# A change to a kernel

A Trainium2 kernel in Tile. Each change is traced through the code before it is run; then its result is given, and at the end why.

## The inputs

From the reference program:

~~~python
D_MODEL = 1024
BATCH = 1
SEQ = 256
DEPTH = 1
MLSTM_HEADS = 4
MLSTM_HEAD_DIM = 256
MLSTM_WIDTH = MLSTM_HEADS * MLSTM_HEAD_DIM
MLSTM_CONV = 4
MLSTM_CHUNK = 64
MOBA_HEADS = 8
MOBA_HEAD_DIM = 128
MOBA_WIDTH = MOBA_HEADS * MOBA_HEAD_DIM
MOBA_BLOCK = 256
MOBA_TOPK = 3
MOBA_Q_CHUNK = 32
NUM_BUCKETS = 32
REL_MAX_DISTANCE = 128
D_FF = 2816
FFN_CONV = 3
ALPHA = (2 * DEPTH) ** 0.25
BETA = (8 * DEPTH) ** -0.25
LN_EPS = 1e-5
SPLIT_SIZES = (MLSTM_WIDTH, MLSTM_WIDTH, MLSTM_WIDTH, MLSTM_WIDTH,
               MLSTM_HEADS, MLSTM_HEADS,
               MOBA_WIDTH, MOBA_WIDTH, MOBA_WIDTH,
               D_MODEL, D_MODEL)
N_IN = 4 * MLSTM_WIDTH + 2 * MLSTM_HEADS + 3 * MOBA_WIDTH + 2 * D_MODEL
MLSTM_V_START = 2 * MLSTM_WIDTH
MLSTM_F_START = 4 * MLSTM_WIDTH + MLSTM_HEADS
MOBA_V_START = 4 * MLSTM_WIDTH + 2 * MLSTM_HEADS + 2 * MOBA_WIDTH
kernel_name = "hybrid_mlstm_moba_convffn_deepnorm"
~~~

The reference program's inputs, by name, type and shape:

~~~text
x: float32 [1, 256, 1024]
w_in: float32 [1, 1024, 9224]
b_in: float32 [1, 9224]
conv_qk: float32 [1, 4, 2048]
mlstm_norm: float32 [1, 1024]
rel_bias: float32 [32, 8]
w_branch_a: float32 [1, 1024, 1024]
w_branch_b: float32 [1, 1024, 1024]
w_out: float32 [1, 1024, 1024]
ln1_g: float32 [1, 1024]
ln1_b: float32 [1, 1024]
w_up: float32 [1, 1024, 5632]
conv_ffn: float32 [1, 3, 5632]
w_down: float32 [1, 2816, 1024]
ln2_g: float32 [1, 1024]
ln2_b: float32 [1, 1024]
~~~

## The kernel

This version passes the check below. Parts that the changes do not touch are left out, as marked.

~~~python
import math
from contextlib import ExitStack
import numpy as np
import concourse.bass as bass
import concourse.tile as tile
from concourse import mybir
from concourse._compat import with_exitstack
F32 = mybir.dt.float32
F32R = mybir.dt.float32r
BF16 = mybir.dt.bfloat16
AF = mybir.ActivationFunctionType
ALU = mybir.AluOpType
PSUM = bass.MemoryType.PSUM
DRAM = bass.MemoryType.DRAM
P = 128
S = 256
D = 1024
KT = D // P
# ... lines 19 to 21 left out
NB = 32
# ... lines 23 to 25 left out
ATT_SCALE = 128.0 ** -0.5
NEG = -1.0e30
LTOE = 384
WCOLS = KT * 264 + 64
# ... lines 30 to 34 left out
def chunk_order():
# ... lines 36 to 45 left out
    assert sum(k == "up" for k, _ in order) == NF and sum(k == "dn" for k, _ in order) == NF // 2
# ... lines 47 to 55 left out
class Kernel:
    def __init__(self, ctx, tc, wst, wif, xt, x, vec, rows, bif, rel, ident, onehot, out):
        self.ctx, self.tc, self.nc = ctx, tc, tc.nc
        self.wst, self.wif_d, self.xt_d, self.x_d, self.vec_d = wst, wif, xt, x, vec
        self.rows_d, self.bif_d, self.rel_d = rows, bif, rel
        self.ident_d, self.onehot_d, self.out = ident, onehot, out
        self.order = chunk_order()
        self.raw, self.w, self.extra, self.summed = {}, {}, {}, {}
        self.evac, self.side_pe, self.side_elem, self.mixed = {}, {}, {}, {}
# ... lines 65 to 71 left out
    def split_into(self, wh, wl, raw):
        self.nc.scalar.copy(wh, raw)
        self.nc.vector.tensor_sub(wl, raw, wh.bitcast(F32))
    def split(self, s):
        for f in self.split_parts(s):
            f()
    def split_parts(self, s):
# ... lines 79 to 88 left out
        e, z, n, _ = odd(*self.order[s])
# ... lines 90 to 96 left out
            self.summed[self.order[s][1] - (NF // 2 - 3)] = s, raw
        return [lambda c=c: self.split_into(*c) for c in cuts]
    def row_sums(self, n):
        s, raw = self.summed[n]
        for k in range(2):
            self.nc.scalar.activation(self.st[0]["r"], raw[:, k * D:(k + 1) * D], AF.Copy,
                                      accum_out=self.sums[:, n, k, 0:1])
    def split_sums(self, n):
        s, _ = self.summed.pop(n)
        a = self.col(s, D)
        wh, wl = (bass.AP(t.tensor, t.offset + D, [list(t.ap[0]), [a, 2], [1, 2]]) for t in self.w[s])
        self.split_into(wh, wl, self.sums[:, n])
    def col(self, s, c):
        e, z, n, _ = odd(*self.order[s])
        return c + (e if c >= 256 else 0) + (z if c >= 2048 - n else 0)
    def mm3(self, ps, ah, al, bh, bl, start, stop, first=None, only=(0, 1, 2)):
        a = (ah if first is None else first, ah, al)
        b = (bh, bl, bh)
        for i in only:
            self.nc.tensor.matmul(ps, a[i], b[i], start=start and i == 0, stop=stop and i == 2)
    def mm_feat(self, s, ps, xh, xl, mid=None):
        wh, wl = self.w.pop(s)
        _, _, n, first = odd(*self.order[s])
        ks = list(range(KT))
        for i, j in enumerate((1, 0) if first and n == P else (0, 1)):
            if i and mid:
                mid()
            js = ks[-1:] + ks[:-1] if first and 256 - n <= j * P else ks
            for k in js:
                a = self.col(s, k * 256 + j * P)
                self.mm3(ps[:, j, :], wh[:, a:a + P], wl[:, a:a + P], xh[:, k, :], xl[:, k, :], k == js[0],
                         k == js[-1])
    def mm_tok(self, s, ps, xh, xl, toks=(0, 1), kouter=False, ks=range(KT), first=None, only=(0, 1, 2),
               ends=(0, KT - 1)):
        todo = [(k, t) for k in ks for t in toks] if kouter else [(k, t) for t in toks for k in ks]
        for k, t in todo:
            c = slice(t * P, (t + 1) * P)
            a = self.col(s, k * 256)
            wh, wl = (w[:, a:a + 256] for w in self.w[s])
            self.mm3(ps[t], xh[:, k, c], xl[:, k, c], wh, wl, k == ends[0], k == ends[1],
                     first if (k, t) == todo[0] else None, only)
    def ps_main(self, name):
        return self.psum.tile([P, 2, 256], F32, tag="mm", name=name, bufs=3)
    def ps_side(self, shape, name):
        return self.psum.tile(shape, F32, tag="sd", name=name, bufs=5)
    def run(self):
        tc, nc, ctx = self.tc, self.nc, self.ctx
        const = ctx.enter_context(tc.tile_pool(name="const", bufs=1))
        self.stream = ctx.enter_context(tc.tile_pool(name="stream", bufs=3))
        self.psum = ctx.enter_context(tc.tile_pool(name="psum", bufs=1, space=PSUM))
        dram = ctx.enter_context(tc.tile_pool(name="dram", bufs=1, space=DRAM))
        self.const = const
        ctx.enter_context(tc.manual_schedule())
        y_cm = tc.tile_pool(name="y", bufs=1, side="right")
        yp = y_cm.__enter__()
        mix_cm = tc.tile_pool(name="mix", bufs=1)
        mp = mix_cm.__enter__()
        self.yp, self.mp = yp, mp
        pre_cm = tc.tile_pool(name="pre", bufs=1)
        self.xp = xp = pre_cm.__enter__()
        warm = xp.tile([P, 512], BF16, name="warm")
        nc.vector.memset(warm, 0.0)
        wps = self.ps_side([P, 512], "warm_ps")
        for i in range(8):
            nc.tensor.matmul(wps, warm[:, :P], warm, start=True, stop=True)
        xraw = xp.tile([P, KT, S], F32, tag="xraw", name="xraw")
        xth = mp.tile([P, KT, S], F32R, name="xth")
        xtl = mp.tile([P, KT, S], F32R, name="xtl")
        self.xth, self.xtl = xth, xtl
        bo = xp.tile([P, D], F32, name="bo")
        self.bvm = mp.tile([P, D], F32, name="bvm")
# ... lines 168 to 175 stand in the diff
        self.sg = {"ga": sga, "gb": yp.tile([P, KT, S], F32, name="sgb")}
        yah, yal = (yp.tile([P, KT * S + 64], F32R, name=n) for n in ("yah", "yal"))
        self.yah, self.yal = (t[:, 0:KT * S].rearrange("p (k s) -> p k s", k=KT) for t in (yah, yal))
        self.ybh = yp.tile([P, KT, S], F32R, name="ybh")
        self.ybl = yp.tile([P, KT, S], F32R, name="ybl")
        self.sigo = sigo = mp.tile([P, 2, D], F32, name="sigo")
        self.ident, self.vec = ident, vec
        raw = [self.stream.tile([P, 2048], F32, tag="raw", name=f"raw{s}", bufs=3) for s in range(2)]
        raw += [self.sg["gb"].rearrange("p k s -> p (k s)"), sigo.rearrange("p k s -> p (k s)")]
        whl = [tuple(self.stream.tile([P, WCOLS], F32R, tag=n, name=f"{n}{s}", bufs=3) for n in ("wh", "wl"))
               for s in (0, 2, 3)]
        whl.insert(1, tuple(t[:, 24:24 + KT * S] for t in (yah, yal)))
        whl[2], whl[3] = (tuple(t[:, 48:48 + KT * 264] for t in whl[s]) for s in (2, 3))
        brow = sga[0:1, :, :].rearrange("p k s -> p (k s)")
        dma = nc.sync.dma_start
        cut = [(k // 4, slice(k % 4 * 512, k % 4 * 512 + 512)) for k in range(KT)]
        pieces = {0: 1, 1: 1, 2: 1, 3: 1, 4: 2, 6: 2}
        for k, (s, c) in enumerate(cut):
            dma(xraw[:, k], self.xt_d[:, k])
            for t in (2, 3, s) if k < 2 else (2, s, 3):
                if t == s:
                    dma(raw[s][:, c], self.wst[s, :, c])
                elif k in pieces:
                    d = slice(k * 256, (k + pieces[k]) * 256)
                    dma(raw[t][:, d], self.wst[t, :, d])
                if t == 3 and k == 0:
                    nc.gpsimd.dma_start(self.wif, self.wif_d)
            if k == 3:
                dma(brow.rearrange("p (a d) -> p a d", a=2), self.rows_d[0:2, :].unsqueeze(0))
# ... lines 205 to 215 stand in the diff
            if k == 0:
                nc.gpsimd.tensor_copy(self.xfirst, xth[:, 0, 0:P])
            n = pieces.get(k, 0)
            d = slice(k * 256, (k + n) * 256)
            if n:
                self.split_into(whl[2][0][:, d], whl[2][1][:, d], raw[2][:, d])
            if k >= 2:
                self.split_into(whl[s][0][:, c], whl[s][1][:, c], raw[s][:, c])
            if k == 0:
                self.split_into(v3[0][:, :, 256:264], v3[1][:, :, 256:264], self.wif)
            if n:
                self.split_into(*(t[:, k:k + n, 0:256] for t in v3),
# ... lines 228 to 246 stand in the diff
                   for n in ("qm", "km", "kb")}
        self.qb = [mp.tile([P, 2, P], d, name=f"qb{n}") for n, d in (("h", F32R), ("l", F32R), ("f", F32))]
        self.kbf = mp.tile([P, 2, P], F32, name="kbf")
        self.vb = [mp.tile([P, S], d, name=f"vb{n}") for n, d in (("h", F32R), ("l", F32R), ("f", F32))]
        self.vmh = mp.tile([P, 2, 258], F32R, name="vmh")
        self.vml = mp.tile([P, 2, 258], F32R, name="vml")
        for j in range(2):
            g.memset(self.vmh[:, j, 256:258].bitcast(F32), 1.0)
            g.memset(self.vml[:, j, 256:258].bitcast(F32), 0.0)
        self.cbuf = mp.tile([P, 2, S + 3], F32, name="cbuf")
        for j in range(2):
            g.memset(self.cbuf[:, j, 0:3], 0.0)
        self.nM = mp.tile([P, S], F32, name="nM")
        self.nMb = mp.tile([P, S], F32, name="nMb")
        self.toe = mp.tile([P, 2, S], F32, name="toe")
        self.cv = {n: mp.tile([P, 2, S], F32, name="cv" + n) for n in ("qm", "km")}
        self.ones4 = xp.tile([4, 2 * S], F32, name="ones4")
        g.memset(self.ones4[:, 0:S], 1.0)
        g.memset(self.ones4[:, S:2 * S], 0.0)
        self.mhalf = const.tile([P, 2], F32, name="mhalf")
        for j in range(2):
            g.memset(self.mhalf[:, j:j + 1], -0.5)
        N = len(self.order)
        self.start_g = {}
        for s, (kind, i) in enumerate(self.order):
# ... lines 272 to 290 stand in the diff
            if s == 10:
                pre_cm.__exit__(None, None, None)
                self.open_att(att_cm.__enter__())
            if s == first["wa"]:
                self.elem_work(s)
                att_cm.__exit__(None, None, None)
                mix_cm.__exit__(None, None, None)
                self.open_post(post_cm.__enter__())
                mg = mg_cm.__enter__()
                self.mgh = mg.tile([P, KT, S], F32R, name="mgh")
                self.mgl = mg.tile([P, KT, S], F32R, name="mgl")
            if s == first["wo"]:
                self.elem_work(s)
                y_cm.__exit__(None, None, None)
                zp = ahead_cm.__enter__()
                for j in range(2):
                    self.extra[first["up"] + j] = tuple(
                        zp.tile([P, 2112], F32R, name=f"ahead{n}{j}") for n in "hl")
            if s == first["up"]:
                self.elem_work(s)
                mg_cm.__exit__(None, None, None)
                self.fp = ffn_cm.__enter__()
                self.fp.tile([P, 24], F32, name="gap")
            late = s == first["up"]
            self.elem_work(s, [] if late else self.split_parts(s + 2))
            self.load(s + 5)
            if s in (first["wo"], first["wo"] + 1):
                self.split(s + 4)
            getattr(self, "step_" + kind)(s, i)
            for f in self.side_pe.pop(s, []):
                f()
            if late:
                self.split(s + 2)
        self.finish()
        ahead_cm.__exit__(None, None, None)
        ffn_cm.__exit__(None, None, None)
        post_cm.__exit__(None, None, None)
    def elem_work(self, s, split=()):
        work = self.evac.pop(s - 1, [])
        work = (list(work) if isinstance(work, (list, tuple)) else [work]) + self.side_elem.pop(s, [])
        work = self.mixed.pop(s, lambda w: w)(work)
        split = list(split)
        for f in work:
            if f is not None:
                f()
            elif split:
                split.pop(0)()
        for f in split:
            f()
    def open_att(self, ap):
        self.ap = ap
        self.pt = [(ap.tile([P, 2, P], F32R, name=f"pth{i}"), ap.tile([P, 2, P], F32R, name=f"ptl{i}"),
                    ap.tile([P, P], F32, name=f"ptf{i}")) for i in range(2)]
    def backward(self, t):
        return bass.AP(t.tensor, t.offset + S - 1, [list(t.ap[0]), [-1, S]])
    def load_band(self, g):
        t = self.table[2 * g:2 * g + 2, 1:S + 1].unsqueeze(0)
        rows = bass.AP(t.tensor, t.offset, [[1, P], *t.ap[1:]])
        self.nc.gpsimd.dma_start(self.toe, rows)
    def step_o(self, whl, bo):
        nc = self.nc
        mm = nc.tensor.matmul
        banks = [[self.ps_side([P, 512], f"ps_o0{t}") for t in "ab"]]
        banks += [[t.rearrange("p a b -> p (a b)")[:, 0:n] for t in (self.ps_main(f"ps_o{c}a"),
                                                                   self.ps_side([P, 2, 256], f"ps_o{c}b"))]
                  for c, n in ((2, 256), (3, 264))]
        self.psg = banks[2]
        def rows(k):
            a, b = (t[:, k % 4 * 512:k % 4 * 512 + 512] for t in whl[k // 4])
            for i, n in ((1, 256), (2, 264), (0, 0)) if k < 2 else ((1, 256), (0, 0), (2, 264)):
                yield (banks[i], *((t[:, k * n:k * n + n] for t in whl[i + 1]) if i else (a, b)))
        for k in range(KT):
            def go(ps, x, w, start, stop):
                for t in range(2):
                    mm(ps[t], x[:, k, t * P:(t + 1) * P], w, start=start and k == 0, stop=stop and k == KT - 1)
# ... lines 366 to 369 left out
        cols = [slice(0, 512), slice(512, 768), slice(768, D)]
        def add(i, t):
            c = cols[i]
            nc.vector.tensor_add(self.sigo[:, t, c], banks[i][t][:, 0:c.stop - c.start], bo[:, c])
        def sig(i):
            so = self.sigo[:, :, cols[i]]
            nc.scalar.activation(so, so, AF.Sigmoid)
        self.o_sums = [lambda i=i, t=t: add(i, t) for i in (2, 1) for t in range(2)]
        self.evac[3] = [lambda t=t: add(0, t) for t in range(2)] + [None, None]
        self.side_elem.setdefault(5, []).extend([lambda i=i: sig(i) for i in range(3)])
    def step_conv(self, s, n, g):
        nc = self.nc
        ps = self.ps_main(f"ps_{n}{g}")
# ... lines 383 to 386 left out
        vec = self.vec
        def tap(t, j):
            c = V_CQK + t * 16 + ct + j
            return vec[:, c:c + 1]
        def taps():
            for j in range(2):
                nc.scalar.activation(buf[:, j, 3:], ps[:, j, :], AF.Identity, bias=vec[:, vb + j:vb + j + 1])
            for j in range(2):
                nc.scalar.activation(cv[:, j, :], buf[:, j, 3:], AF.Copy, scale=tap(3, j))
            for t in (2, 1, 0):
                for j in range(2):
                    nc.vector.scalar_tensor_tensor(cv[:, j, :], buf[:, j, t:t + S], tap(t, j), cv[:, j, :],
                                                   op0=ALU.mult, op1=ALU.add)
        def act():
            for m in ("qm", "km"):
                nc.scalar.activation(self.cv[m], self.cv[m], AF.Silu)
            for m in ("qm", "km"):
                self.split_into(*self.hl[m], self.cv[m])
        self.evac[s] = [taps, None, None, act] if n == "km" else [taps]
    def step_qm(self, s, g, *a):
        self.step_conv(s, "qm", g)
    def step_km(self, s, g, *a):
        self.step_conv(s, "km", g)
    def step_qb(self, s, g, *a):
        ps = self.ps_main(f"ps_qb{g}")
        self.mm_feat(s, ps, self.xth, self.xtl)
        h, l, f = self.qb
        self.evac[s] = lambda: self.split_heads(ps, V_BQB + 2 * g, slice(P, S), h, l, f)
    def step_kb(self, s, g, *a):
        ps = self.ps_main(f"ps_kb{g}")
        self.mm_feat(s, ps, self.xth, self.xtl)
        h, l = self.hl["kb"]
        self.evac[s] = lambda: self.split_heads(ps, V_BKB + 2 * g, slice(0, S), h, l, self.kbf)
    def split_heads(self, ps, voff, part, h, l, f):
        nc = self.nc
        bias = [self.vec[:, voff + j:voff + j + 1] for j in range(2)]
        for j in range(2):
            nc.scalar.activation(h[:, j, :], ps[:, j, part], AF.Identity, bias=bias[j])
        for j in range(2):
            nc.scalar.activation(f[:, j, :], ps[:, j, 0:P], AF.Identity, bias=bias[j])
        for j in range(2):
            nc.vector.scalar_tensor_tensor(l[:, j, :], ps[:, j, part], bias[j], h[:, j, :].bitcast(F32),
                                           op0=ALU.add, op1=ALU.subtract)
    def step_vm(self, s, g, *a):
        nc = self.nc
        ps = self.ps_main(f"ps_vm{g}")
        self.mm_tok(s, [ps[:, 0, :], ps[:, 1, :]], self.xth, self.xtl, first=self.xfirst)
        tmp = self.mp.tile([P, 2, 256], F32, tag="vtmp", name=f"vtmp{g}")
        def add():
            row = self.bvm[:, g * 256:(g + 1) * 256].unsqueeze(1).to_broadcast([P, 2, 256])
            nc.vector.tensor_add(tmp, ps, row)
        def cut():
            self.split_into(self.vmh[:, :, 0:256], self.vml[:, :, 0:256], tmp)
        self.evac[s] = [add, cut]
    def step_vb(self, s, g, *a):
        nc = self.nc
        ps = self.ps_main(f"ps_vb{g}")
        self.mm_tok(s, [ps[:, 0, :], ps[:, 1, :]], self.xth, self.xtl, first=self.xfirst if g == NG - 1 else None)
        h, l, f = self.vb
        def evac():
            self.split_into(h, l, ps[:, 0, :])
            nc.scalar.copy(f, ps[:, 1, :])
        self.evac[s] = evac
    def step_gate(self, s, n, g, voff):
        nc = self.nc
        ps = self.ps_main(f"ps_{n}{g}")
        self.mm_feat(s, ps, self.xth, self.xtl)
        def evac():
            for j in range(2):
                b = self.vec[:, voff + 2 * g + j:voff + 2 * g + j + 1]
                nc.scalar.activation(self.sg[n][:, 2 * g + j, :], ps[:, j, :], AF.Identity, bias=b)
        self.evac[s] = evac
    def step_ga(self, s, g, *a):
# ... lines 460 to 540 stand in the diff
        st = {}
        b = self.start_g[g]
        def row_m():
            nc.sync.dma_start(self.nMb, self.mrows[g:g + 1, :].to_broadcast([P, S]))
        def pe_s():
            qh, ql = self.hl["qm"]
            kh, kl = self.hl["km"]
            pss = self.ps_side([P, 2, S], f"pss{g}")
            for k in range(2):
                self.mm3(pss[:, 1, :], kh[:, k, 0:P], kl[:, k, 0:P], qh[:, k, :], ql[:, k, :], k == 0, k == 1)
            for k in range(2):
                nc.tensor.matmul(pss[:, 0, P:], self.cv["km"][:, k, P:], self.cv["qm"][:, k, P:],
# ... lines 553 to 560 stand in the diff
            a.activation(wt[:, 1:3, :], psw, AF.Exp, bias=self.gcol[:, 0, g:g + 1])
            nc.gpsimd.affine_select(wt[:, 0:2, :], wt[:, 0:2, :], pattern=[[0, 2], [1, P]], base=0,
                                    channel_multiplier=-1, compare_op=ALU.is_ge, fill=0.0)
            st["wt"] = wt
        def el_s():
            sp = st["wt"]
            src = st["pss"].rearrange("p t c -> p (t c)")[:, P:]
            v.scalar_tensor_tensor(sp.rearrange("p t c -> p (t c)"), src, 1.0 / 16.0,
                                   sp.rearrange("p t c -> p (t c)"), op0=ALU.mult, op1=ALU.mult)
            sph = self.ap.tile([P, 3, P], F32R, tag="sph", name=f"sph{g}")
            spl = self.ap.tile([P, 3, P], F32R, tag="spl", name=f"spl{g}")
            a.copy(sph, sp)
            st["sp"] = (sph, spl)
            st["spf"] = sp
        def el_s2():
            sph, spl = st["sp"]
            v.tensor_sub(spl, st["spf"], sph.bitcast(F32))
        def pe_n():
            sph, spl = st["sp"]
            n0 = self.ps_side([P, 258], f"psn0_{g}")
            n1 = self.ps_side([P, 258], f"psn1_{g}")
            vh, vl = self.vmh, self.vml
            self.mm3(n0, sph[:, 1, :], spl[:, 1, :], vh[:, 0, :], vl[:, 0, :], True, True)
            self.mm3(n1, sph[:, 2, :], spl[:, 2, :], vh[:, 0, :], vl[:, 0, :], True, False)
            self.mm3(n1, sph[:, 0, :], spl[:, 0, :], vh[:, 1, :], vl[:, 1, :], False, True)
            st["n"] = (n0, n1)
        def el_n1():
            mv = self.ap.tile([P, 2, 2], F32, tag="mv", name=f"mv{g}")
            den = self.ap.tile([P, 2], F32, tag="den", name=f"den{g}")
            scl = self.ap.tile([P, 2], F32, tag="scl", name=f"scl{g}")
            yt = self.ap.tile([P, 2, S], F32, tag="yt", name=f"yt{g}")
            bs = self.ap.tile([P, 2, 6], F32, tag="bs", name=f"bs{g}")
            n = st["n"]
            T = range(2)
            for t in T:
                v.bn_stats(bs[:, t, :], n[t][:, 0:S])
            for t in T:
                v.tensor_scalar(den[:, t:t + 1], n[t][:, S:S + 1], -1.0, None, op0=ALU.mult)
            for t in T:
                v.scalar_tensor_tensor(den[:, t:t + 1], n[t][:, S:S + 1], self.floor[:, t, g:g + 1], den[:, t:t + 1],
                                       op0=ALU.max, op1=ALU.max)
            for t in T:
                v.bn_aggr(mv[:, t, :], bs[:, t, :])
            v.reciprocal(den, den)
            st["nn"] = mv, den, scl, yt
        def el_n1b():
            mv, den, scl, yt = st["nn"]
            n = st["n"]
            for t in range(2):
                v.scalar_tensor_tensor(yt[:, t, :], n[t][:, 0:S], mv[:, t, 0:1],
                                       self.sigo[:, t, g * S:(g + 1) * S], op0=ALU.subtract, op1=ALU.mult)
                if t == 0:
                    v.tensor_mul(scl, mv[:, :, 1], den)
            v.tensor_mul(scl, scl, den)
            v.tensor_scalar(scl, scl, EPS, None, op0=ALU.add)
            nc.gpsimd.tensor_tensor(scl, scl, self.mhalf, op=ALU.pow)
            st["yt"], st["scl"], st["den"] = yt, scl, den
        def el_n2():
            yt, scl = st["yt"], st["scl"]
            v.tensor_mul(scl, scl, st["den"])
            for t in range(2):
                a.activation(yt[:, t, :], yt[:, t, :], AF.Copy, scale=scl[:, t:t + 1])
        def pe_y():
            psy = self.ps_side([P, 2, S], f"psy{g}")
            for j in range(2):
                for t in range(2):
                    nc.tensor.transpose(psy[:, j, t * P:(t + 1) * P], st["yt"][:, t, j * P:(j + 1) * P], self.ident)
            st["psy"] = psy
        def el_y():
            for j in range(2):
                c = 2 * g + j
                gain = self.vec[:, V_NORM + c:V_NORM + c + 1]
                a.activation(self.yah[:, c, :], st["psy"][:, j, :], AF.Copy, scale=gain)
                v.scalar_tensor_tensor(self.yal[:, c, :], st["psy"][:, j, :], gain, self.yah[:, c, :].bitcast(F32),
                                       op0=ALU.mult, op1=ALU.subtract)
        def pe_l(i):
            qh, ql, qf = self.qb
            kh, kl = self.hl["kb"]
            ps = self.ps_side([P, 2, S], f"psl{g}_{i}")
# ... lines 640 to 648 left out
        def el_l(i):
# ... lines 650 to 654 left out
            toe = self.backward(self.toe[:, i, :])
            seg = ((lg[:, 0, :], ps[:, 0, 0:P], toe[:, P:2 * P]),
                   (lg[:, 1:3, :].rearrange("p t c -> p (t c)"), ps[:, 1, :], toe))
            for t, (o, p, tb) in enumerate(seg):
                v.tensor_tensor_reduce(out=o, in0=p, in1=tb, scale=ATT_SCALE, scalar=-3.0e38, op0=ALU.add, op1=ALU.max,
                                       accum_out=mx[:, t:t + 1])
            v.tensor_scalar(mx, mx, -1.0, None, op0=ALU.mult)
            st["p", i] = lg
            st["m", i] = seg, mx, sm
        def el_e(i):
            seg, mx, sm = st["m", i]
            for t, (o, p, tb) in enumerate(seg):
                a.activation(o, o, AF.Exp, bias=mx[:, t:t + 1], accum_out=sm[:, t:t + 1])
        def el_l2(i):
            seg, mx, sm = st["m", i]
            v.reciprocal(sm, sm)
            for t, (o, p, tb) in enumerate(seg):
                a.activation(o, o, AF.Copy, scale=sm[:, t:t + 1])
        def pe_t(i):
            ps = self.ps_side([P, 3, P], f"pst{g}_{i}")
            for k in range(3):
                nc.tensor.transpose(ps[:, k, :], st["p", i][:, k, :], self.ident)
            st["t", i] = ps
        def el_t(i):
# ... lines 679 to 681 left out
            a.copy(tf, ps[:, 2, :])
        def pe_o():
            ps = self.ps_side([P, 2, S], f"pso{g}")
# ... lines 685 to 694 left out
        def el_o():
            ps = st["o"]
            for i in range(2):
                h = 2 * g + i
                bias = self.vec[:, V_BVB + h:V_BVB + h + 1]
                a.activation(self.ybh[:, h, :], ps[:, i, :], AF.Identity, bias=bias)
                v.scalar_tensor_tensor(self.ybl[:, h, :], ps[:, i, :], bias, self.ybh[:, h, :].bitcast(F32),
                                       op0=ALU.add, op1=ALU.subtract)
        def at(where, k, f):
            where.setdefault(b + k, []).append(f)
        if g:
            at(self.side_elem, 1, lambda: self.load_band(g))
        o = int(g < NG - 1)
        at(self.side_elem, 3 + o, row_m)
        at(self.side_pe, 4 + o, pe_s)
        at(self.side_pe, 4 + o, lambda: pe_l(0))
        at(self.side_pe, 5 + o, lambda: pe_l(1))
        at(self.side_pe, 5 + o, pe_n)
        if o:
            self.mixed[b + 6] = lambda w: [el_w, lambda: el_l(0), w[0], lambda: el_e(0), el_s, lambda: el_l2(0),
                                           el_s2] + w[1:]
        else:
            self.mixed[b + 5] = lambda w: [w[0], el_w, lambda: el_l(0), w[1], lambda: el_e(0), el_s,
                                           lambda: el_l2(0), el_s2] + w[2:]
        if g == 0:
            at(self.side_elem, 6, lambda: self.floor_exp())
        at(self.side_pe, 6 + o, lambda: pe_t(0))
        at(self.side_pe, 6 + o, lambda: pe_t(1))
        self.mixed[b + 6 + o] = lambda w: [lambda: el_l(1), lambda: el_e(1), el_n1] + w + [lambda: el_l2(1), el_n1b]
        at(self.side_pe, 7 + o, pe_y)
        at(self.side_pe, 7 + o, pe_o)
        self.mixed[b + 7 + o] = lambda w: [lambda: el_t(0), el_n2, lambda: el_t(1)] + w
        at(self.side_elem, 8 + o, el_y)
        at(self.side_elem, 8 + o, el_o)
    def open_post(self, pp):
# ... lines 730 to 735 left out
        self.x1h = pp.tile([P, KT, S], F32R, name="x1h")
        self.x1l = pp.tile([P, KT, S], F32R, name="x1l")
    def load_ln_rows(self, i):
        self.lnrow = []
        for j in range(2):
            t = self.pp.tile([P, D], F32, tag=f"lnrow{j}", name=f"lnrow{i}{j}")
            self.nc.gpsimd.dma_start(t, self.rows_d[2 + 2 * i + j:3 + 2 * i + j, :].to_broadcast([P, D]))
            self.lnrow.append(t)
    def step_wa(self, s, c, *a):
        nc = self.nc
        ps = self.ps_main(f"ps_wa{c}")
# ... lines 747 to 752 left out
    def step_wb(self, s, c, *a):
        nc = self.nc
        ps = self.ps_main(f"ps_wb{c}")
        self.mm_feat(s, ps, self.ybh, self.ybl)
        def evac():
# ... lines 758 to 763 left out
            nc.scalar.copy(h, gb)
            nc.vector.tensor_sub(l, gb, h.bitcast(F32))
        self.evac[s] = evac
    def step_wo(self, s, c, *a):
        nc, v = self.nc, self.nc.vector
        if c == 0:
            self.st = [self.ln_tiles(f"1_{t}") for t in range(2)]
            a0 = [self.ps_side([P, 512], f"mix0{h}") for h in range(2)]
            a1 = [self.ps_side([P, 512], "mix10"), self.ps_side([P, 256], "mix11"), self.ps_side([P, 256], "mix12")]
            self.acc = [a0, a1]
            self.dst = [[a0[0][:, 0:256], a0[0][:, 256:512], a0[1][:, 0:256], a0[1][:, 256:512]],
                        [a1[0][:, 0:256], a1[0][:, 256:512], a1[1], a1[2]]]
        w0 = s - c
        def mm(t, cc, ks=range(KT)):
            self.mm_tok(w0 + cc, [self.dst[0][cc], self.dst[1][cc]], self.mgh, self.mgl, toks=(t,), ks=ks)
        def pre(t, cols, bank):
            self.ln_part(self.st[t], self.xtok[:, t, :], self.acc[t][bank], cols)
        if c == 0:
            self.mm_tok(s, [self.dst[0][0], self.dst[1][0]], self.mgh, self.mgl, kouter=True)
# ... lines 783 to 792 left out
        elif c == 2:
# ... lines 794 to 797 left out
            self.side_pe.setdefault(s, []).append(lambda: self.x1_transpose(0, 0))
            self.evac[s] = [lambda: self.x1_split(0, 0)]
        else:
# ... lines 801 to 805 left out
            mm(1, 3, range(5, KT))
# ... lines 807 to 818 left out
    def ln_part(self, st, res, acc, cols):
        v = self.nc.vector
        c = slice(*cols)
        v.scalar_tensor_tensor(st["r"][:, c], res[:, c], ALPHA, acc, op0=ALU.mult, op1=ALU.add)
# ... lines 823 to 829 left out
    def ln_apply(self, out, st, cols):
        self.ln_center(st, cols)
        self.ln_gain(out, st, cols)
    def ln_center(self, st, cols):
        v = self.nc.vector
        for c in cols:
            v.scalar_tensor_tensor(st["r"][:, c], st["r"][:, c], st["mv"][:, 0:1], self.lnrow[0][:, c],
                                   op0=ALU.subtract, op1=ALU.mult)
    def ln_gain(self, out, st, cols):
        v = self.nc.vector
        for c in cols:
            v.scalar_tensor_tensor(out[:, c], st["r"][:, c], st["rs"], self.lnrow[1][:, c],
                                   op0=ALU.mult, op1=ALU.add)
# ... lines 843 to 846 left out
    def x1_transpose(self, t, h):
        ps = self.ps_main(f"ps_t{t}{h}").rearrange("p a b -> p (a b)")
        for k in range(4):
            kk = 4 * h + k
            self.nc.tensor.transpose(ps[:, k * P:(k + 1) * P], self.x1[:, t, kk * P:(kk + 1) * P], self.ident)
# ... lines 852 to 857 left out
    def step_up(self, s, i, *a):
        if i == 0:
            self.hid = {}
            self.pt_up = [self.ps_side([P, 2, S], f"ps_up{j}") for j in range(2)]
        if i < 2:
            ks = list(range(i, KT)) + [0] * i
            for k in ks:
                if i == 0 and k == KT - 1:
# ... lines 866 to 870 left out
            if i == 0:
# ... lines 872 to 875 left out
                self.side_pe.setdefault(s, []).append(trans)
# ... lines 877 to 879 left out
            def copy():
                for j in range(2):
                    self.nc.scalar.copy(tu[:, j], self.pt_up[j])
            def back():
                for j in range(2):
                    ps = self.ps_side([P, 2, S], f"ps_upT{j}")
                    for f in range(2):
                        for t in range(2):
                            self.nc.tensor.transpose(ps[:, f, t * P:(t + 1) * P], tu[:, j, t, f * P:(f + 1) * P],
                                                     self.ident)
                    self.pt_up[j] = ps
            self.evac[s] = copy
# ... lines 892 to 894 left out
        ps = self.ps_main(f"ps_up{i}")
# ... lines 896 to 902 left out
    def up_evac(self, i, get_ps):
        v, act, pp = self.nc.vector, self.nc.scalar, self.fp
        st = {}
        def tap(t, j):
            c = V_CFF + t * 2 * NF + j * NF + i
            return self.vec[:, c:c + 1]
        def conv():
# ... lines 910 to 913 left out
            for t in (1, 0):
                o = 2 - t
                for j in range(2):
                    v.scalar_tensor_tensor(cu[:, j, o:], ps[:, j, :S - o], tap(t, j), cu[:, j, o:],
                                           op0=ALU.mult, op1=ALU.add)
# ... lines 919 to 934 left out
    def step_dn(self, s, d, *a):
        nc = self.nc
        if d == 0:
            self.st = [self.ln_tiles(f"2_{t}") for t in range(2)]
            a0 = [self.ps_side([P, 512], f"ffn0{h}") for h in range(2)]
            a1 = [self.ps_side([P, 512], f"ffn1{h}") for h in range(2)]
# ... lines 941 to 944 left out
            self.quarter = self.ps_side([P, 256], "ffn12")
        d0 = NF // 2 - 3
        def mm(dd, kk, t, ps, cols, fresh=0):
            b = self.col(self.order.index(("dn", dd)), kk * D)
            w = [x[:, b + cols[0]:b + cols[1]] for x in self.w[self.order.index(("dn", dd))]]
# ... lines 950 to 952 left out
        def part(t, q):
            ps, cols = self.acc[t][q]
            self.ln_part(self.st[t], self.x1[:, t, :], ps, cols)
        if d < d0:
            for kk in range(2):
                for t in range(2):
                    for ps, cols in self.acc[t]:
                        mm(d, kk, t, ps, cols)
            self.w.pop(s)
            if d == d0 - 1:
                r = self.st[1]["r"]
                def so_far(q):
                    ps, cols = self.acc[1][q]
                    c = slice(*cols)
                    nc.vector.scalar_tensor_tensor(r[:, c], self.x1[:, 1, c], ALPHA, ps, op0=ALU.mult, op1=ALU.add)
# ... lines 968 to 972 left out
        (p0, c0), (p1, c1) = self.acc[1]
# ... lines 974 to 980 left out
        else:
            if d == d0 + 1:
                for k in ks:
                    mm(*k, 1, p0, c0, 2 * d0)
                def add():
                    r = self.st[1]["r"][:, 0:512]
                    nc.vector.tensor_add(r, r, p0)
                self.evac[s] = [add]
            else:
                for k in ks:
                    mm(*k, 1, p1[:, 0:258], (768, D + 2), 2 * d0)
# ... lines 992 to 1000 left out
    def finish(self):
# ... lines 1002 to 1006 left out
        ps = self.acc[1][1][0]
        lo, mid, hi = slice(0, 512), slice(512, 768), slice(768, D)
        v.tensor_scalar(mean, ps[:, 256:257], total, 1.0 / D, op0=ALU.add, op1=ALU.mult)
        act.activation(junk, r[:, lo], AF.Square, bias=mean, scale=-1.0, accum_out=s0)
        v.scalar_tensor_tensor(r[:, hi], ps[:, 0:256], mean, r[:, hi], op0=ALU.subtract, op1=ALU.add)
        act.activation(junk[:, 0:256], r[:, hi], AF.Square, scale=1.0 / 32.0, accum_out=s1)
        v.scalar_tensor_tensor(c[:, lo], r[:, lo], mean, gain[:, lo], op0=ALU.subtract, op1=ALU.mult)
        g.tensor_scalar(s0, s0, 1.0 / D, EPS, op0=ALU.mult, op1=ALU.add)
        v.tensor_mul(c[:, hi], r[:, hi], gain[:, hi])
# ... lines 1016 to 1021 left out
        for q in (slice(0, 384), slice(384, 768), hi):
            v.scalar_tensor_tensor(c[:, q], c[:, q], rs, bias[:, q], op0=ALU.mult, op1=ALU.add)
# ... lines 1024 to 1039 left out
_INS = ["wst", "wif", "xt", "x", "vec", "rows", "bif", "rel", "ident", "onehot"]
def _buckets(n):
    half = NB // 2
    nf = np.maximum(n, half).astype(np.float32)
    large = half + (np.log(nf / np.float32(half)) / math.log(REL_MAX / half) * (NB - half)).astype(np.int32)
    return np.where(n < half, n, np.minimum(large, NB - 1))
def _layout(w_in, b_in, conv_qk, mlstm_norm, rel_bias, w_branch_a, w_branch_b, w_out, ln1_g, ln1_b, w_up, conv_ffn,
            w_down, ln2_g, ln2_b, x):
    def cols(w, off, n=256):
        return w[:, off:off + n].reshape(KT, P, n).transpose(1, 0, 2).reshape(P, KT * n)
# ... lines 1050 to 1052 left out
    wst = np.empty((len(order), P, 2048), np.float32)
    up = w_up.reshape(KT, P, 2, NF, P)
    for s, (kind, i) in enumerate(order):
# ... lines 1056 to 1061 left out
        elif kind in flat:
            wst[s] = cols(flat[kind], i * 256)
        else:
            wst[s] = cols(w_in, start[kind] + i * 256)
    def col(a):
        return a.reshape(-1, P).T
    vec = np.concatenate(
        [col(b_in[o:o + D]) for o in (O_QM, O_KM, O_QB, O_KB, O_VB, O_GA, O_GB)]
        + [col(conv_qk), col(mlstm_norm), col(ln1_g), col(ln1_b), col(conv_ffn)], axis=1)
    rows = np.stack([b_in[O_O:O_O + D], b_in[O_VM:O_VM + D], ln1_g, ln1_b, ln2_g, ln2_b])
    dist = 255 - np.arange(LTOE)
    onehot = ((np.arange(NB)[:, None] == _buckets(np.maximum(dist, 0))[None, :]) & (dist >= 0)[None, :])
    return {
        "wst": wst,
        "wif": cols(w_in, O_I, 8).reshape(P, KT, 8),
        "xt": x[0].T.reshape(KT, P, S).transpose(1, 0, 2),
        "x": x[0],
        "vec": vec,
        "rows": rows,
        "bif": b_in[O_I:O_I + 8].reshape(1, 8),
        "rel": rel_bias,
        "ident": np.eye(P, dtype=np.float32),
        "onehot": onehot.astype(np.float32),
    }
def kernel(**inputs):
    import concourse.bacc as _bacc
    from concourse.bass_utils import run_bass_kernel_spmd as _run
    inputs = {k: np.asarray(v) for k, v in inputs.items()}
# ... lines 1090 to 1093 left out
    for name in _INS:
        a = np.ascontiguousarray(lay[name])
        arrays[f"in_{name}_dram"] = a
        args.append(nc.dram_tensor(f"in_{name}_dram", a.shape, mybir.dt.from_np(a.dtype), kind="ExternalInput").ap())
    args.append(nc.dram_tensor("out_0_dram", (1, S, D), F32, kind="ExternalOutput").ap())
# ... lines 1099 to 1102 left out
~~~

## The check

Each version is built for the chip and then run in the instruction-level simulator with its race detector on. The run must end, and the outputs must be finite and agree with the reference within bounds. A version can fail by a data race, a semaphore race, a deadlock, NaN or inf, wrong values, a read of memory that it has not written, or a refusal by the build. The simulator fills memory that was never written with NaN and refuses most reads of bytes that still belong to an earlier tile. Tile gives a tile its slot at its first write; tiles of one tag take their slots in the order in which the code first writes them, while other ready work may be reordered; a deadlock over slots is found when the kernel is built. The race detector takes semaphore waits and drains, with what follows from them, as order. Queue order serves between TensorE's matmuls and transposes, except in the row-tile case below; on another engine it does not order a compute instruction's write after an earlier compute instruction's read, whatever the distance. It also counts as data races, when nothing orders them, two engines on one PSUM bank and 32-partition quadrant, reads included; two matmuls from different row tiles of one tiling mode into one bank and quadrant; and two Pool instructions in which different Q7 cores both read or both write the same 16 partitions, the cores being counted from each operand's start partition. A wait on an engine's compute instruction covers its earlier compute instructions. Most reads of SBUF or PSUM bytes last written under another tensor's name are refused, padding included.

## Change 1, to the kernel above

~~~diff
--- before.py
+++ after.py
@@ -168,8 +168,7 @@
         bif = xp.tile([P, 8], F32, name="bif")
         ident = const.tile([P, P], F32, name="ident")
         vec = const.tile([P, NV], F32, name="vec")
-        rel = xp.tile([2 * NB, 8], F32, name="rel")
-        onehot = xp.tile([2 * NB, S], F32, name="onehot")
+        rel = xp.tile([8, NB], F32, name="rel")
         self.wif = xp.tile([P, KT, 8], F32, name="wif")
         self.xfirst = mp.tile([P, P + 16], F32R, name="xfirst")[:, 16:]
         sga = yp.tile([P, KT, S], F32, name="sga")
@@ -205,11 +204,7 @@
                 dma(bif, self.bif_d.to_broadcast([P, 8]))
         nc.gpsimd.partition_broadcast(bo, brow[:, 0:D])
         nc.gpsimd.partition_broadcast(self.bvm, brow[:, D:2 * D])
-        twice = (2, NB)
-        small = [(vec, self.vec_d), (ident, self.ident_d)]
-        for t, d in ((rel, self.rel_d.unsqueeze(0).to_broadcast([*twice, 8])),
-                     (onehot, self.onehot_d[:, 0:S].unsqueeze(0).to_broadcast([*twice, S]))):
-            small.append((t, d))
+        small = [(vec, self.vec_d), (ident, self.ident_d), (rel, self.rel_d.rearrange("b h -> h b"))]
         v3 = [t.rearrange("p (k f) -> p k f", k=KT) for t in whl[3]]
         for k, (s, c) in enumerate(cut):
             self.split_into(xth[:, k], xtl[:, k], xraw[:, k])
@@ -228,19 +223,13 @@
                                 raw[3][:, d].rearrange("p (k f) -> p k f", k=n))
             if k < 2:
                 self.split_into(whl[s][0][:, c], whl[s][1][:, c], raw[s][:, c])
-        both = xp.tile([2 * NB, 8], F32R, name="relhl")
-        oneh = self.ybl.rearrange("p k s -> p (k s)")[0:2 * NB, 0:S]
-        def rel_split():
-            nc.scalar.copy(both, rel)
-            nc.scalar.copy(oneh, onehot)
-            nc.vector.tensor_sub(both[NB:], rel[NB:], both[NB:].bitcast(F32))
         self.step_o(whl, bo)
         for s in range(4, 9):
             if s == 7:
                 self.split(4)
             self.load(s)
             if s < 6:
-                for _ in range(2):
+                for _ in range(2 if s == 4 else 1):
                     dma(*small.pop(0))
         g = nc.gpsimd
         self.hl = {n: (mp.tile([P, 2, S], F32R, name=n + "h"), mp.tile([P, 2, S], F32R, name=n + "l"))
@@ -272,19 +261,20 @@
             if kind == "qm":
                 self.start_g[i] = s
         self.pst = {}
-        self.rel_bias_expand(both, oneh, rel_split)
+        self.table = dram.tile([8, LTOE], F32, name="table")
+        self.mrows = dram.tile([4, S], F32, name="mrows")
         self.gates_schedule(bif)
+        self.gate_sums()
+        self.rel_bias_expand(rel)
         for gi in range(NG):
             self.group_schedule(gi)
-        self.table = dram.tile([8, LTOE], F32, name="table")
-        self.mrows = dram.tile([4, S], F32, name="mrows")
         att_cm = tc.tile_pool(name="att", bufs=1)
         post_cm = tc.tile_pool(name="post", bufs=1)
         mg_cm = tc.tile_pool(name="merged", bufs=1)
         ffn_cm = tc.tile_pool(name="ffn", bufs=1)
         ahead_cm = tc.tile_pool(name="ahead", bufs=1, side="right")
         first = {k: self.order.index((k, 0)) for k in ("wa", "wo", "up")}
-        for f in [self.gate_sums] + self.o_sums:
+        for f in self.o_sums:
             f()
         self.split(5)
         for s, (kind, i) in list(enumerate(self.order))[4:]:
@@ -460,81 +450,77 @@
         self.step_gate(s, "ga", g, V_BGA)
     def step_gb(self, s, g, *a):
         self.step_gate(s, "gb", g, V_BGB)
-    def rel_bias_expand(self, rel, onehot, split):
-        nc = self.nc
-        st = {}
-        def pe():
-            st["ps"] = ps = self.ps_side([8, S], "ps_rel")
-            nc.tensor.matmul(ps, rel, onehot, start=True, stop=True)
-        def elem():
-            ev = self.xp.tile([8, LTOE], F32, name="ev")
-            nc.vector.tensor_scalar(ev[:, P:LTOE], self.backward(st["ps"]), 1.0 / ATT_SCALE, None, op0=ALU.mult)
-            nc.vector.memset(ev[:, 0:P], NEG)
-            nc.gpsimd.dma_start(self.table, ev)
-            self.load_band(0)
-        self.side_elem.setdefault(4, []).append(split)
-        self.mixed[4] = lambda w: w[-1:] + w[:-1]
-        self.side_pe.setdefault(4, []).append(pe)
-        self.side_elem.setdefault(5, []).append(elem)
+    def rel_bias_expand(self, rel):
+        g = self.nc.gpsimd
+        ev = self.xp.tile([8, LTOE], F32, name="ev")
+        g.memset(ev[:, 0:P], NEG)
+        bucket = _buckets(np.arange(S))
+        one = int(np.argmax(bucket[1:] == bucket[:-1]))
+        runs = [(0, one, 0)]
+        for b in range(one, NB):
+            d = np.flatnonzero(bucket == b)
+            runs.append((int(d[0]), int(d[-1]) + 1, b))
+        for lo, hi, b in runs:
+            src = rel[:, b:b + 1].to_broadcast([8, hi - lo]) if lo else rel[:, 0:hi]
+            g.tensor_scalar(ev[:, P + lo:P + hi], src, 1.0 / ATT_SCALE, None, op0=ALU.mult)
+        g.dma_start(self.table, ev)
+        self.load_band(0)
     def gates_schedule(self, bif):
         nc, mp = self.nc, self.xp
         st = {}
-        v = nc.vector
+        v, g = nc.vector, nc.gpsimd
         def e0():
-            gt = mp.tile([P, 2, 8], F32, name="gt")
+            big = mp.tile([P, KT, S], F32, tag="xraw", name="gates")
+            g.memset(big[:, 7, :], 0.0)
+            g.memset(big[0:32, 0:6:5, :], 0.0)
+            gt, gx = big[:, 7, 0:P], big[:, 7, P:2 * P]
+            g4 = gt.rearrange("p (t w c) -> p t w c", t=2, w=2)
             for t in range(2):
-                v.tensor_add(gt[:, t, :], self.psg[t][:, 256:264], bif)
-            st["gt"] = gt
-        def p0():
-            ps = self.ps_side([4, 2, S], "ps_gt")
-            for w in range(2):
-                for t in range(2):
-                    nc.tensor.transpose(ps[:, w, t * P:(t + 1) * P], st["gt"][:, t, 4 * w:4 * w + 4], self.ident)
-            st["ps"] = ps
+                v.tensor_add(g4[:, t, :, 0:4], self.psg[t][:, 256:264].rearrange("p (w c) -> p w c", w=2),
+                             bif.rearrange("p (w c) -> p w c", w=2))
+            v.transpose(gx, gt)
+            for j in range(4):
+                src = gx[32 * j:32 * j + 4, :].rearrange("p (t w c) -> p w t c", t=2, w=2)
+                dst = big[0:4, 0:4:3, :].rearrange("p w (t j c) -> p w t j c", t=2, j=4)[:, :, :, j, :]
+                g.tensor_copy(dst, src)
+            st["g"] = G, t1, F, fs, M, nFM = [big[0:4, k, :] for k in range(6)]
+            st["big"] = big
         def e1():
-            ps = st["ps"]
-            big = mp.tile([P, KT, S], F32, tag="xraw", name="gates")
-            fs, t1, F, G, M, nFM, nM = (big[0:4, k, :] for k in range(7))
-            v.tensor_copy(fs, ps[:, 1, :])
+            G, t1, F, fs, M, nFM = st["g"]
             v.scalar_tensor_tensor(t1, fs, -1.0, fs, op0=ALU.mult, op1=ALU.min)
-            st["g"] = fs, t1, F, G, M, nFM, nM
         def e1a():
             t1 = st["g"][1]
             nc.scalar.activation(t1, t1, AF.Exp)
             nc.scalar.activation(t1, t1, AF.Ln, bias=1.0)
         def e1b():
-            fs, t1, F, G, M, nFM, nM = st["g"]
+            G, t1, F, fs, M, nFM = st["g"]
             one = self.ones4[:, 0:S]
             v.scalar_tensor_tensor(fs, fs, 0.0, t1, op0=ALU.min, op1=ALU.subtract)
             v.tensor_tensor_scan(F, one, fs, 0.0, op0=ALU.mult, op1=ALU.add)
         def e1c():
-            fs, t1, F, G, M, nFM, nM = st["g"]
-            v.tensor_sub(G, st["ps"][:, 0, :], F)
+            G, t1, F, fs, M, nFM = st["g"]
+            v.tensor_sub(G, G, F)
             v.tensor_tensor_scan(M, self.ones4[:, S:2 * S], G, 0.0, op0=ALU.max, op1=ALU.max)
         def e1d():
-            fs, t1, F, G, M, nFM, nM = st["g"]
+            G, t1, F, fs, M, nFM = st["g"]
             v.tensor_scalar(self.nM[0:4, :], M, -1.0, None, op0=ALU.mult)
             v.scalar_tensor_tensor(nFM, F, -1.0, M, op0=ALU.mult, op1=ALU.subtract)
-            st.update(G=G, nFM=nFM)
             nc.sync.dma_start(self.mrows, self.nM[0:4, :])
-        def p1():
-            ps = self.ps_side([P, 2, 2, 4], "ps_gc")
-            for w, n in enumerate(("G", "nFM")):
-                for t in range(2):
-                    nc.tensor.transpose(ps[:, w, t, :], st[n][:, t * P:(t + 1) * P], self.ident[0:4, 0:4])
-            st["gc"] = ps
-        def e2():
-            self.gcol = self.const.tile([P, 2, 4], F32, name="gcol")
+        def e1e():
+            big = st["big"]
+            for w, k in enumerate((0, 5)):
+                v.transpose(big[0:32, 1 + w, :], big[0:32, k, :])
+            cols = self.const.tile([P, 2, 2, 4], F32, name="gcol")
+            for j in range(4):
+                src = big[0:32, 1:3, :].rearrange("p w (t j c) -> p w t j c", t=2, j=4)[:, :, :, j, 0:4]
+                g.tensor_copy(cols[32 * j:32 * j + 32], src)
+            self.gcol = cols[:, 0]
             self.floor = self.const.tile([P, 2, 4], F32, name="floor")
-            nc.scalar.copy(self.gcol, st["gc"][:, 0])
-            self.floor_exp = lambda: nc.scalar.activation(self.floor, st["gc"][:, 1], AF.Exp)
+            self.floor_exp = lambda: nc.scalar.activation(self.floor, cols[:, 1], AF.Exp)
         b = self.start_g[0]
         self.gate_sums = e0
-        self.side_pe.setdefault(b, []).append(p0)
         self.mixed[b + 1] = lambda w: w[0:1] + [e1, None, None] + w[1:] + [e1a]
-        self.mixed[b + 2] = lambda w: w + [e1b, None, e1c, None, e1d]
-        self.side_pe.setdefault(b + 5, []).append(p1)
-        self.gate_cols = e2
+        self.mixed[b + 2] = lambda w: w + [e1b, None, e1c, None, e1d, e1e]
     def group_schedule(self, g):
         nc = self.nc
         v, a = nc.vector, nc.scalar
@@ -553,8 +539,6 @@
                                  start=k == 0, stop=k == 1)
             st["pss"] = pss
         def el_w():
-            if g == 0:
-                self.gate_cols()
             wt = self.ap.tile([P, 3, P], F32, tag="wt", name=f"wt{g}")
             psw = self.nMb
             a.activation(wt[:, 0, :], psw[:, P:], AF.Exp, bias=self.gcol[:, 1, g:g + 1])
~~~

### Trace

1. The diff, hunk by hunk.
- Hunk 1: `rel` becomes [8, 32] fp32 in `xp`; the `onehot` tile goes.
- Hunk 2: `small` drops to three entries; `rel` is loaded from `self.rel_d.rearrange("b h -> h b")`.
- Hunk 3: `both`, `oneh` (a view of `ybl`) and `rel_split` go; pops from `small` become 2 and 1.
- Hunk 4: `table` and `mrows` are allocated earlier; `gate_sums()` and `rel_bias_expand(rel)` are called before the `o_sums`.
- Hunk 5a: the bias table is built on GpSimd into `ev`; `ps_rel`, the call of `backward` on it, `mixed[4]` and the bias table's side work at steps 4 and 5 go.
- Hunk 5b: gate transposes move to `v.transpose` and Pool copies inside `big` (tag `xraw`); `ps_gt`, `ps_gc`, `gt` go; `gcol` becomes [128,2,2,4] in SBUF.
- Hunk 6: `gate_cols()` leaves `el_w`.

2. `small`: s=4 pops 2 (`vec`, `ident`), s=5 pops 1 (`rel`); three entries, three pops. The `rel` source has a strided last dim, which the Trainium skill, DMA: Bandwidth & Descriptors, lowers to one descriptor per element: 256 descriptors, far under 65,535. `rel_d` is [32, 8], as the old `to_broadcast([2, NB, 8])` shows, so [8, 32] fits.

3. Old table values. `dist = 255 - arange(384)`, so column c of the onehot is distance 255−c; `ps[h, c] = rel[bucket(255−c), h]`. `backward` reverses it: `ev[h, 128+d] = rel[bucket(d), h] / ATT_SCALE`, d = 0..255.

4. New table values. `REL_MAX` is left out; with the reference's 128: d<16 gives bucket d; d=16 gives 16; d=17 gives 16+int(ln(17/16)/ln 8 ·16 = 0.47) = 16. So `one` = 16. The first run (0,16,0) has `lo` = 0 and copies `rel[:, 0:16]` into `ev[:, 128:144]`. Bucket 16: d=16..18 (d=18: 0.91); bucket 17: d=19, 20 (1.32, 1.72); d=21: 2.09. Could a bucket be empty, breaking `d[0]`? The step per d is at most 0.47, so none is skipped. Bucket 31 starts at 16·8^(15/16) ≈ 112.4, d=113..255, ending at `ev[:, 384]`. The runs tile 128..384, the memset covers 0..128, and values match step 3. All operands lie on partitions 0-7, Q7 core 0. A zero-step source on Pool `tensor_scalar`: the Trainium skill does not say.

5. Slot of `big`. Tag `xraw`, one slot. First write is now `g.memset(big[:, 7, :], 0.0)` in `e0`, after `step_o`. Readers of `xraw` are the `split_into(xth[:, k], xtl[:, k], xraw[:, k])` calls, all traced earlier and depending on nothing later. No slot cycle. `e1e` runs at step b+2, alongside `e1d`, which already used `big`, so the release at `s == 10` is as before.

6. First transpose. `gt` = `big[:, 7, 0:128]`, viewed (t=2, w=2, c=32); `g4[:, t, w, 0:4]` takes 4 gates, the other 28 columns are the memset zeros. `v.transpose(gx, gt)` works in 32×32 blocks, as the Trainium skill, VectorE: DVE Perf Modes, states: `gx[32j+a, 32B+b] = gt[32j+b, 32B+a]`, B = 2t+w. So `gx[32j+head, (t,w,b)]` is gate w, head, token t·128+32j+b. `dst` rows `0:4:3` = 0 and 3, column t·128+32j+c. Row 0 = `G` gets w=0 (old `ps[:, 0]`), row 3 = `fs` gets w=1 (old `ps[:, 1]`). j=0..3 fill all 256 columns. In and out of the transpose are disjoint.

7. Scan chain. `t1`=row 1, `F`=row 2, `M`=row 4, `nFM`=row 5, each written on partitions 0-3 before being read; `G = G − F` in place equals the old formula. All SBUF inputs start at partition 0, so the quadrant hang does not arise.

8. Second transpose. `0:6:5` zeroes rows 0 and 5 on partitions 0-31, so `big[0:32, k, :]` is wholly written under the name `gates`. Outputs overwrite rows 1 and 2; the last reader of `F` is `nFM` in `e1d`, traced before, and Tile orders it. `out[b, t·128+32j+a] = in[a, t·128+32j+b]`; `cols[32j+b, w, t, a]` = value for head a, token t·128+32j+b. That is the old `gc[:, w, t, :]` layout. `cols` is fully written by j=0..3; `gcol` and `floor_exp` are bound at step b+2, used at b+6.

9. Pool neighbours in `e0`. Memset A writes row 7 on 128 partitions, memset B rows 0 and 5 on partitions 0-31; the cores match partitions in both, bytes disjoint. The four copies all write `big[0:4]`, start partition 0, core 0 each. Their sources start at 0, 32, 64, 96 with 4 partitions. Counting cores from each operand's start, each source is read by core 0, and they read different 16-partition groups. Does a different core read the same group? Copy j=1 reads partitions 32-35 with core 0; memset A wrote them with core 2, but the chain memset → `tensor_add` → `v.transpose` → copy carries waits. Other Pool readers of partitions 32-47 nearby: none printed unordered; the `load_band` DMA is not a read by a core.

10. Pool neighbours in `e1e`. All four copies read `big[0:32]` from start 0: cores 0 and 1 on groups 0 and 1 every time, no clash among reads. Writes: j=0 → partitions 0-31, j=1 → 32-63, j=2 → 64-95, j=3 → 96-127, each counted as cores 0, 1. Disjoint groups among themselves. Against other Pool instructions: for j=1, group 2 (partitions 32-47) is written by core 0, while any 128-partition Pool write puts core 2 on that group. Earlier such writes (memset A, `vmh`, `cbuf`, `mhalf` memsets) precede the `e0` copies in Pool's stream; the copies feed `e1`, whose wait on Pool covers its earlier instructions, and `e1e`'s copies wait on the DVE transposes that follow. These are ordered.

11. Later Pool writes: `affine_select(wt[:, 0:2, :], ...)` in `el_w` waits on `a.activation(..., bias=self.gcol[...])`, which waits on all four copies, since `gcol` spans 128 partitions. Ordered. Reads in step 9 again: copy j=1 reads group 2 with core 0; the last full-width Pool read before is `tensor_copy(self.xfirst, xth[:, 0, 0:P])`, core 2. It precedes memset A in Pool's stream, and DVE's wait on memset A covers it. Between `e0` and `affine_select` no other full-width Pool compute instruction is printed; `self.load` is left out.

12. Legality. Copies whose input and output start in different partitions use starts 0/32/64/96, on SBUF only; the Trainium skill, VectorE: DVE Perf Modes, lists the start-partition refusal for two-input ops, not copies. The access patterns have at most three free dims. Whether `v.transpose` accepts [32, 256] and 4-byte data: only multiples of 32 are required.

13. Removed blocks. Three `sd` allocations go, lowering PSUM pressure. `mixed[4]` rotated the `split` to the front; without both, the step-4 list is `evac[3]` as before. `floor_exp` on ScalarE no longer reads PSUM. `ybl` loses an early writer and an early reader. Space: `gcol` grows 32 bytes, `onehot` frees 1 KiB.

14. Weighing. Values, slots and initialisation close. The riskiest new access is `g.tensor_copy(cols[32 * j:32 * j + 32], src)` with shifted cores; it is closed by the wait of `v.transpose` before it and by `el_w`'s `bias=self.gcol` after it. The residual risks are a Pool-core race with unseen code and a refusal of the shifted Pool copies. The forecast is a pass.

Verdict before the run: it passes the check (chance of passing: 62 in 100).

### Result

The version passed the check. It also gave the right result on a Trainium2 chip.

## Why change 1 passed

A near version read memory that it had not written, or went out of bounds:

~~~text
RuntimeError: Attempt to read data for sbuf tensor gates_417 (id: 63) accessed memory that's potentially conflicting with
  - xraw_88 (line 162, id: 7)
~~~

From that version to this one:

~~~diff
--- before.py
+++ after.py
@@ -473,4 +473,5 @@
             big = mp.tile([P, KT, S], F32, tag="xraw", name="gates")
             g.memset(big[:, 7, :], 0.0)
+            g.memset(big[0:32, 0:6:5, :], 0.0)
             gt, gx = big[:, 7, 0:P], big[:, 7, P:2 * P]
             g4 = gt.rearrange("p (t w c) -> p t w c", t=2, w=2)
~~~

The place most open to failure is the second transpose in `e1e`, `v.transpose(big[0:32, 1 + w, :], big[0:32, k, :])` for k = 0 and 5. It reads 32 partitions × 256 columns of each row. The gate chain fills only 4 of those partitions, because `G` and `nFM` are `big[0:4, k, :]`.

`big` shares `tag="xraw"` with the input tile, so partitions 4 to 31 of those rows hold bytes last written under the name `xraw`. The line `g.memset(big[0:32, 0:6:5, :], 0.0)` writes rows 0 and 5 on all 32 partitions under the name `gates` first.

The near version lacks only that line. Its message names a read of `gates_417` conflicting with `xraw_88`. It names no instruction; the reader is likely the transpose with k = 0, the first read of those partitions.

The deciding rule is the check's, echoed by the message: most reads of bytes last written under another tensor's name are refused, padding included. The copies after the transpose keep only columns `0:4` of each 32-block, so the stale partitions would likely not reach `cols` (not run on a chip). The kernel before the change also put `big` in that slot, but read only `big[0:4, k, :]`, each row written first.

The trace in hindsight. The forecast was right. Step 8 decided it: `0:6:5` zeroes rows 0 and 5 on partitions 0-31 under the name `gates`. Step 14 ranked the shifted Pool copies as riskiest, while the near version failed without that memset.

Step 4, "The step per d is at most 0.47, so none is skipped": with truncation to float32 aside, recounted 16·ln(17/16)/ln 8 = 0.47; it holds.

Step 4 assumed `REL_MAX` = 128, step 2 inferred the shape of `rel_d`, and step 11 rested on the left-out `self.load`. The pass and the chip run settle the zero-step Pool source, the shifted copies and the fp32 `v.transpose`; the race detector reported no Pool-core race.

To carry over. When a TensorE transpose of a few partitions is replaced by the 32×32-block `v.transpose`, check that all 32 input partitions were written under the tile's own name, above all where its tag reuses an earlier tile's slot.
